# A change to a kernel

A Trainium2 kernel in Tile. Each change is traced through the code before it is run; then its result is given, and at the end why.

## The inputs

From the reference program:

~~~python
D_MODEL = 1024
BATCH = 1
SEQ = 256
DEPTH = 2
EPS = 1e-6
MLA_HEADS = 8
MLA_Q_LORA = 256
MLA_KV_LORA = 128
MLA_NOPE = 128
MLA_ROPE = 64
MLA_V = 128
MLA_QK = MLA_NOPE + MLA_ROPE
MLA_IN = MLA_Q_LORA + MLA_KV_LORA + MLA_ROPE
ROPE_THETA = 10000.0
Q_BLOCK = 128
MLSTM_HEADS = 8
MLSTM_V = D_MODEL // MLSTM_HEADS
MLSTM_QK = MLSTM_V // 2
MLSTM_QK_TOT = MLSTM_HEADS * MLSTM_QK
MLSTM_V_TOT = MLSTM_HEADS * MLSTM_V
MLSTM_IN = 2 * MLSTM_QK_TOT + MLSTM_V_TOT + D_MODEL + 2 * MLSTM_HEADS
MLSTM_CHUNK = 64
CONV_W = 4
GATE_CAP = 15.0
D_FF = 7 * D_MODEL // 2
N_EXPERTS = 8
TOP_K = 2
N_EVEN = (DEPTH + 1) // 2
N_ODD = DEPTH // 2
kernel_name = 'hybrid_mla_mlstm_moe_trunk'
~~~

The reference program's inputs, by name, type and shape:

~~~text
x: float32 [1, 256, 1024]
positions: int32 [1, 256]
norm_mix: float32 [2, 1024]
norm_ffn: float32 [2, 1024]
final_norm: float32 [1024]
mla_w_in: float32 [1, 1024, 448]
mla_q_norm: float32 [1, 256]
mla_w_qb: float32 [1, 256, 1536]
mla_kv_norm: float32 [1, 128]
mla_w_kvb: float32 [1, 128, 2048]
mla_w_out: float32 [1, 1024, 1024]
mlstm_w_in: float32 [1, 1024, 3088]
mlstm_conv_w: float32 [1, 4, 1024]
mlstm_conv_b: float32 [1, 1024]
mlstm_gate_b: float32 [1, 16]
mlstm_head_norm: float32 [1, 1024]
mlstm_w_out: float32 [1, 1024, 1024]
ffn_w_gate: float32 [1, 1024, 3584]
ffn_w_up: float32 [1, 1024, 3584]
ffn_w_down: float32 [1, 3584, 1024]
moe_router: float32 [1, 1024, 8]
moe_w_gate: float32 [1, 8, 1024, 3584]
moe_w_up: float32 [1, 8, 1024, 3584]
moe_w_down: float32 [1, 8, 3584, 1024]
~~~

## The kernel

This version passes the check below. Parts that the changes do not touch are left out, as marked.

~~~python
from contextlib import ExitStack
from functools import partial
import numpy as np
import concourse.bass as bass
import concourse.tile as tile
from concourse import mybir
from concourse.masks import make_identity
from concourse._compat import with_exitstack
F32 = mybir.dt.float32
F32R = mybir.dt.float32r
BF16 = mybir.dt.bfloat16
I32 = mybir.dt.int32
AF = mybir.ActivationFunctionType
OP = mybir.AluOpType
AX = mybir.AxisListType
P = 128
S = 256
NT = S // P
D = 1024
KB = D // P
EPS = 1e-6
HEADS = 8
Q_LORA, KV_LORA, NOPE, ROPE, VD = 256, 128, 128, 64, 128
QK = NOPE + ROPE
MLA_IN = Q_LORA + KV_LORA + ROPE
DFF = 3584
NCH = DFF // 512
NE = 8
MASKED = -1e30
SHIFT = 1000.0
TWO_PI = 6.283185307179586
NB_RAW = 10
NB_HI = 4
NB_LO = 4
AHEAD = 3
PUT_OFF = "put off"
# ... lines 37 to 43 stand in the diff
        m, e = np.frexp(rest)
        piece = float(np.ldexp(np.floor(m * 2**bits), e - bits))
        parts.append(piece)
        rest -= piece
    parts.append(float(np.float32(rest)))
    return parts
@with_exitstack
def trunk(ctx: ExitStack, tc: tile.TileContext, out, rope_inv, x, positions, norm_mix, norm_ffn,
          final_norm, mla_w_in, mla_q_norm, mla_w_qb, mla_kv_norm, mla_w_kvb, mla_w_out, mlstm_w_in,
          mlstm_w_gates, mlstm_conv_w, mlstm_conv_b, mlstm_gate_b, mlstm_head_norm, mlstm_w_out, ffn_w_gate,
          ffn_w_up, ffn_w_down, moe_w_gate, moe_w_up, moe_w_down, router_rows):
    nc = tc.nc
    one = ctx.enter_context(tc.tile_pool(name="one", bufs=1))
    weights = ctx.enter_context(tc.tile_pool(name="weights", bufs=1))
    big = ctx.enter_context(tc.tile_pool(name="big", bufs=1))
    work = ctx.enter_context(tc.tile_pool(name="work", bufs=2))
    psum = ctx.enter_context(tc.tile_pool(name="psum", bufs=1, space=bass.MemoryType.PSUM))
    count = [0]
    def uniq(name):
        count[0] += 1
        return f"{name}_{count[0]}"
    def const(shape, dtype, name):
        return one.tile(shape, dtype, name=name, tag=name)
    def bigt(shape, dtype, name):
        return big.tile(shape, dtype, name=uniq(name), tag="big", bufs=6)
    SINGLE = {"junk", "oh", "slots", "act0", "act1", "hid0", "hid1"}
    SHARED = {"lat": "hid", "qr": "act", "rope_u": "ye_hi", "rope_v": "ye_lo", "pr": "act", "pT": "hid", "conv": "hid",
# ... lines 71 to 77 stand in the diff
        if tag in turn:
            tag += str(turn[tag])
            turn[tag[:-1]] ^= both[0]
        return work.tile(shape, dtype, name=uniq(name), tag=tag, bufs=2 if tag not in SINGLE else 1)
    def ps(tag, shape, dtype=F32):
        return psum.tile(shape, dtype, name=uniq("ps_" + tag), tag=tag, bufs=4)
    def load(src, shape, key=None):
        if key in early:
            return early.pop(key)
        n = int(np.prod(shape[1:]))
        t = weights.tile([P, 2048], F32, name=uniq("raw"), tag="raw", bufs=NB_RAW)
        v = t[:, :n]
        if len(shape) == 3:
            v = v.rearrange("p (k c) -> p k c", k=shape[1])
        nc.sync.dma_start(v, src)
        return v
    early = {}
    put_off = []
    held = []
    chores = []
    begun = [False]
    def load_early(src, key):
        early[key] = bigt([P] + list(src.shape[1:]), F32, "early")
        nc.gpsimd.dma_start(early[key], src)
    def load_parts(e, c, i, tiles):
        early[e, c, i] = tiles
        for n, t in enumerate(tiles):
            nc.sync.dma_start(t, moe_w_down[e, 2 * c + i, :, n // 2, n % 2 * 512:(n % 2 + 1) * 512])
    class Stream:
        def __init__(self):
            self.items, self.ready, self.later, self.at = [], [], [], 0
        def piece(self, src, shape, use, after=None, key=None):
# ... lines 110 to 116 stand in the diff
                return split(v[:, 2 * j:2 * j + 2] if shape[1] == 4 else v[:, j], sub)
            self.items.append((partial(get, 0), lambda w: use(0, w), None))
            self.items.append((partial(get, 1), lambda w: use(1, w), after))
        def fill(self, upto, sub=nc.vector):
            while len(self.ready) < upto and self.at + len(self.ready) < len(self.items):
                self.ready.append(self.items[self.at + len(self.ready)][0](sub))
        def soon(self, n, f):
            self.later.append([n, f])
        def run(self):
            while self.at < len(self.items):
                last = len(self.items) - LAST
                self.fill(min(AHEAD + 1, last - self.at + 1) if self.at < last else AHEAD + 1)
                _, use, after = self.items[self.at]
                use(self.ready.pop(0))
                self.at += 1
# ... lines 132 to 138 left out
    def split(v, sub=nc.vector):
        vs = v if isinstance(v, list) else [v]
        shape = [P, 2, 512] if isinstance(v, list) else list(v.shape)
        n = int(np.prod(shape[1:]))
        hi = weights.tile([P, 1024], F32R, name=uniq("whi"), tag="whi", bufs=NB_HI)[:, :n]
        lo = weights.tile([P, 1024], F32R, name=uniq("wlo"), tag="wlo", bufs=NB_LO)[:, :n]
        if len(shape) == 3:
            hi = hi.rearrange("p (k c) -> p k c", k=shape[1])
            lo = lo.rearrange("p (k c) -> p k c", k=shape[1])
        if chores and begun[0]:
            chores.pop(0)()
        with ExitStack() as order:
            if held:
                for ins in held.pop(0):
                    order.enter_context(tc.issue_after(ins))
            for i, part in enumerate(vs):
                h, l = (hi[:, i], lo[:, i]) if isinstance(v, list) else (hi, lo)
                nc.scalar.copy(h, part)
                if sub == PUT_OFF:
                    put_off.append(partial(nc.vector.tensor_sub, l, part, h.bitcast(F32)))
                elif sub:
                    sub.tensor_sub(l, part, h.bitcast(F32))
        return hi, lo
    def mm3(o, l, r, start, stop):
        nc.tensor.matmul(o, l[0], r[0], start=start, stop=False)
        nc.tensor.matmul(o, l[0], r[1], start=False, stop=False)
        nc.tensor.matmul(o, l[1], r[0], start=False, stop=stop)
    def mm3s(terms):
        for o, l, r, start, _ in terms:
            nc.tensor.matmul(o, l[0], r[0], start=start, stop=False)
# ... lines 169 to 174 stand in the diff
    xv = x.rearrange("o (b p) d -> p (o b) d", p=P)
    nc.sync.dma_start(xs[:, 0], xv[:, 0])
    nc.sync.dma_start(xs[:, 1], xv[:, 1])
    PACKS = [("pack0", [(norm_mix[0:1].rearrange("l (b p) -> (l b) p", p=P), 8)]),
             ("pack1", [(mla_q_norm.rearrange("l (b p) -> (l b) p", p=P), 2), (mla_kv_norm, 1)]),
             ("pack2", [(norm_ffn.rearrange("l (b p) -> (l b) p", p=P), 16),
                        (norm_mix[1:2].rearrange("l (b p) -> (l b) p", p=P), 8),
                        (mlstm_conv_w.rearrange("o w (b p) -> (o w b) p", p=P), 32),
                        (mlstm_conv_b.rearrange("o (b p) -> (o b) p", p=P), 8),
                        (mlstm_head_norm.rearrange("o (b p) -> (o b) p", p=P), 8)])]
# ... lines 185 to 187 left out
    def load_pack(i, queue):
        name, parts = PACKS[i]
        n = sum(rows for _, rows in parts)
        pack = tmp([n, P], F32, name)
        at_row = 0
        for src, rows in parts:
            queue.dma_start(pack[at_row:at_row + rows], src)
            at_row += rows
        packs.append((pack, n))
    load_pack(0, nc.scalar)
    pos_i = tmp([NT, P], I32, "pos_i")
    nc.gpsimd.dma_start(pos_i, positions.rearrange("o (b p) -> (o b) p", p=P))
    inv = const([P, ROPE // 2], F32, "inv")
    nc.scalar.dma_start(inv, rope_inv.to_broadcast([P, ROPE // 2]))
    raw_in = [load(mla_w_in[i], [P, 4, MLA_IN]) for i in range(2)]
    load_pack(1, nc.sync)
    raw_qb = [load(mla_w_qb[0, k * P:(k + 1) * P], [P, HEADS * QK]) for k in range(2)]
    raw_kvb = load(mla_w_kvb[0], [P, HEADS * (NOPE + VD)])
    load_pack(2, nc.sync)
    gate_b = const([P, 2 * HEADS], F32, "gate_b")
    nc.gpsimd.dma_start(gate_b, mlstm_gate_b.to_broadcast([P, 2 * HEADS]))
    onesb = const([P, P], BF16, "onesb")
    nc.vector.memset(onesb, 1.0)
    def keep_warm(n):
        p = ps("b", [P, 512])
        for _ in range(n):
            nc.tensor.matmul(p, onesb, onesb[:, None, :].to_broadcast([P, 4, P]), start=True, stop=True)
    keep_warm(5)
    identb = const([P, P], BF16, "identb")
    nc.gpsimd.tensor_copy(identb, ident)
    tables = const([P, 512], F32, "tables")
    maskq = tables[:, 0:192].bitcast(BF16).rearrange("p (a c) -> p a c", a=3)
    masks = tables[:, 192:384].bitcast(BF16).rearrange("p (a c) -> p a c", a=3)
    for m, sign in ((maskq, 1), (masks, -1)):
        nc.gpsimd.memset(m, 0.0)
        for b in (0, 2):
            nc.gpsimd.affine_select(out=m[:, b], in_=m[:, b], compare_op=OP.is_ge, fill=MASKED, base=0,
                                    pattern=[[-sign, P]], channel_multiplier=sign)
    upto = tables[:, 384:512]
    nc.gpsimd.memset(upto, 1.0)
    nc.gpsimd.affine_select(out=upto, in_=upto, compare_op=OP.is_ge, fill=0.0, base=0,
                            pattern=[[1, P]], channel_multiplier=-1)
    ones = const([P, P], F32, "ones")
    nc.gpsimd.memset(ones, 1.0)
    beforeb = const([P, P], BF16, "beforeb")
    nc.gpsimd.memset(beforeb, 1.0)
    nc.gpsimd.affine_select(out=beforeb, in_=beforeb, compare_op=OP.is_gt, fill=0.0, base=0,
                            pattern=[[1, P]], channel_multiplier=-1)
    earlier = const([P, NE, NE], F32, "earlier")
    nc.gpsimd.memset(earlier, 1.0)
    nc.gpsimd.affine_select(out=earlier, in_=earlier, compare_op=OP.is_gt, fill=0.0, base=0,
                            pattern=[[1, NE], [-1, NE]], channel_multiplier=0)
    R = 32 + HEADS
    gg = const([P, NT, R], F32, "gg")
# ... lines 242 to 247 stand in the diff
    def to_columns(i, c0):
        pack, n = packs[i]
        p = ps("b", [P, n])
        nc.tensor.transpose(p, pack, ident[:n, :n])
        nc.vector.tensor_copy(col[:, c0:c0 + n], p)
    def gain(i):
        return col[:, i:i + 1]
    def rsqrt_steps(ssq, scales, name):
        n = ssq.shape[1]
        v = tmp([P, n], F32, name + "_v")
        y = tmp([P, n], F32, name + "_y")
        t = tmp([P, n], F32, name + "_t")
        yi = y.bitcast(I32)
        steps = [partial(nc.vector.tensor_scalar, v[:, a:b], ssq[:, a:b], 1.0 / width, EPS, op0=OP.mult, op1=OP.add)
                 for a, b, width in scales]
        steps += [partial(nc.vector.tensor_scalar, yi, v.bitcast(I32), 1, None, op0=OP.logical_shift_right),
                  partial(nc.vector.tensor_scalar, yi, yi, -1.0, float(0x5F3759DF), op0=OP.mult, op1=OP.add)]
        each = [slice(i, i + 1) for i in range(n)]
        if n <= NT:
            steps.append(partial(nc.vector.tensor_scalar, v, v, -0.5, None, op0=OP.mult))
        for _ in range(3):
            if n <= NT:
                steps += [partial(nc.vector.scalar_tensor_tensor, t[:, c], y[:, c], v[:, c], y[:, c],
                                  op0=OP.mult, op1=OP.mult) for c in each]
                steps += [partial(nc.vector.scalar_tensor_tensor, y[:, c], t[:, c], 1.5, y[:, c],
                                  op0=OP.add, op1=OP.mult) for c in each]
            else:
                steps += [partial(nc.vector.scalar_tensor_tensor, t, y, -0.5, y, op0=OP.mult, op1=OP.mult),
                          partial(nc.vector.tensor_mul, t, t, v),
                          partial(nc.vector.scalar_tensor_tensor, y, t, 1.5, y, op0=OP.add, op1=OP.mult)]
        return y, steps
    def rsqrt_pool(ssq, width, name):
        v, y, t = (tmp(list(ssq.shape), F32, name + part) for part in ("_v", "_y", "_t"))
        yi = y.bitcast(I32)
        nc.vector.tensor_scalar(v, ssq, 1.0 / width, EPS, op0=OP.mult, op1=OP.add)
        nc.vector.tensor_scalar(yi, v.bitcast(I32), 1, None, op0=OP.logical_shift_right)
        nc.vector.tensor_scalar(yi, yi, -1.0, float(0x5F3759DF), op0=OP.mult, op1=OP.add)
        nc.gpsimd.tensor_scalar(v, v, -0.5, None, op0=OP.mult)
        for _ in range(3):
            nc.gpsimd.tensor_mul(t, y, v)
            nc.gpsimd.tensor_mul(t, t, y)
            nc.gpsimd.tensor_scalar(t, t, 1.5, None, op0=OP.add)
            nc.gpsimd.tensor_mul(y, y, t)
        return y
    def rsqrt(ssq, scales, name):
        y, steps = rsqrt_steps(ssq, scales, name)
# ... lines 294 to 296 left out
    def square_sum(src, acc):
        junk = tmp([P, 1024], BF16, "junk")[:, :int(np.prod(src.shape[1:]))]
        nc.scalar.activation(junk, src, AF.Square, accum_out=acc)
    class Turned:
        def __init__(self, gain0):
            self.gain0, self.p = gain0, {}
        def turn(self, b, h):
            for k in range(4 * h, 4 * h + 4):
                if b == 0 and k % 2 == 0:
                    self.p[k // 2] = ps("a", [P, 2, S])
                nc.tensor.transpose(self.p[k // 2][:, k % 2, b * P:(b + 1) * P], xs[:, b, k * P:(k + 1) * P], ident)
        def parts(self, h):
            if h == 0:
                self.pair = bigt([P, KB, S], F32R, "xT_hi"), bigt([P, KB, S], F32R, "xT_lo")
            for k in (4 * h, 4 * h + 2, 4 * h + 1, 4 * h + 3):
                last = gain_split(self.pair[0][:, k:k + 1], self.pair[1][:, k:k + 1], self.p[k // 2][:, k % 2:k % 2 + 1],
                           self.gain0 + k)
            held[:] = [[(), last], [(), held[-1] if held else (), last, last]][h]
        def done(self, b, h):
            if h == 1:
                for bb in range(NT):
                    self.turn(bb, b)
                self.parts(b)
# ... lines 320 to 323 left out
        def rsqrt(self, name):
            return rsqrt(self.ssq, [(0, NT, D)], name)
    def gain_split(hi, lo, t, i):
        n = t.shape[1]
        for j in range(n):
            first = nc.scalar.activation(hi[:, j], t[:, j], AF.Copy, scale=gain(i + j))
            second = nc.vector.scalar_tensor_tensor(lo[:, j], t[:, j], gain(i + j), hi[:, j].bitcast(F32),
                                                    op0=OP.mult, op1=OP.subtract)
        return first.ins, second.ins
    def tok(pair, k, b):
        return pair[0][:, k, b * P:(b + 1) * P], pair[1][:, k, b * P:(b + 1) * P]
    def at(pair, *idx):
        return pair[0][idx], pair[1][idx]
    def add_to_x(p, b, h):
        nc.vector.tensor_add(xs[:, b, h * 512:(h + 1) * 512], p, xs[:, b, h * 512:(h + 1) * 512])
    def in_order():
        return tc.manual_schedule(engines={nc.tensor.engine, nc.vector.engine, nc.scalar.engine})
    class Out:
        def __init__(self, w, done=None):
            self.w, self.done = w, done
            self.acc = {(b, h): ps("b", [P, 512]) for b in range(NT) for h in range(2)}
        def weights(self, i):
            raw = load(self.w[i], [P, 2, D])
            return [split(raw[:, kk]) for kk in range(2)]
        def rows(self, i, pair, wps=None, between={}):
# ... lines 349 to 392 left out
    sin = const([P, NT, ROPE // 2], F32, "sin")
    cos = const([P, NT, ROPE // 2], F32, "cos")
# ... lines 395 to 397 left out
    for part in _parts_of_two_pi():
# ... lines 399 to 401 left out
    rx, more = rsqrt_steps(ssq, [(0, NT, D)], "mix0")
    steps += more
    def step(n=1):
        for _ in range(min(n, len(steps))):
# ... lines 406 to 438 left out
    nc.scalar.activation(cos, turns, AF.Sin, scale=-1.0, bias=half_pi)
# ... lines 440 to 468 left out
    r, more = rsqrt_steps(ssq, [(0, NT, Q_LORA), (NT, 2 * NT, KV_LORA)], "lat")
# ... lines 470 to 472 left out
    scale = QK ** -0.5
# ... lines 474 to 544 left out
    def heads_out(h2):
# ... lines 546 to 555 left out
        hi = tmp([P, 2, S], F32R, "hT_hi")
        lo = tmp([P, 2, S], F32R, "hT_lo")
# ... lines 558 to 560 left out
    for half in range(2):
# ... lines 562 to 585 left out
        for b in range(NT):
            p = ps("a", [P, 4, VD])
            mm3(p, tok(cT, 2, b), at(wkv4, slice(None), slice(None), slice(NOPE, NOPE + VD)), True, True)
            nc.scalar.activation(vt[:, b, half * 512:(half + 1) * 512].rearrange("p (h c) -> p h c", h=4), p, AF.Copy,
                                 scale=r[:, 2 + b:3 + b])
# ... lines 591 to 622 left out
    def dot(acc, a, b):
        junk = tmp([P, 1024], BF16, "junk")
# ... lines 625 to 630 left out
    x_wr = const([P, NT, NE], F32, "x_wr")
    piece = []
# ... lines 633 to 641 left out
    class Chunk:
        def __init__(self, aT, r, nb, wg, wu, wd, c, down, before):
# ... lines 644 to 646 left out
            for which, w in enumerate((wg, wu)):
                p = [ps("a", [P, 512]) for _ in range(nb)]
                for i in range(2):
                    raw = load(w[c, i], [P, 4, 512])
# ... lines 651 to 656 left out
                for b in range(nb):
# ... lines 658 to 661 left out
                    else:
                        hid = tmp([P, 512], F32, "hid")
# ... lines 664 to 667 left out
        def transposed(self, tags=("hT_hi", "hT_lo")):
            self.parts = parts = []
            for b in range(self.nb):
# ... lines 671 to 673 left out
                hi = tmp([P, 4, P], F32R, tags[0])
                lo = tmp([P, 4, P], F32R, tags[1])
# ... lines 676 to 678 left out
        def finish(self, i):
            raw = load(self.wd[2 * self.c + i], [P, 2, D])
# ... lines 681 to 690 left out
        for kk, h, b in order:
# ... lines 692 to 721 left out
    def by_channel(piece):
        p2 = [ps("a", [P, 2, S]) for _ in range(2)]
        for i in range(2):
            raw = load(mlstm_w_in[piece, i], [P, 4, 512])
# ... lines 726 to 733 left out
    def convolved(c, p):
        src = tmp([P, S], F32, "qks")
        nc.vector.tensor_mul(src, p, rb)
        cv = tmp([P, S], F32, "conv")
        nc.scalar.activation(cv, src, AF.Identity, scale=gain(COL_CW + 3 * 8 + c), bias=gain(COL_CB + c))
# ... lines 739 to 749 left out
    G = 2 * HEADS
# ... lines 751 to 757 left out
    gl = const([P, NT, G], F32, "gl")
# ... lines 759 to 765 left out
    nc.scalar.activation(gl, gl, AF.Tanh, scale=1.0 / 15.0)
    nc.vector.tensor_scalar(gl, gl, 15.0, None, op0=OP.mult)
    lf = const([P, NT, HEADS], F32, "lf")
    nc.scalar.activation(lf, gl[:, :, HEADS:], AF.Exp, scale=-1.0)
    nc.scalar.activation(lf, lf, AF.Ln, bias=1.0)
# ... lines 771 to 774 left out
    nF = const([P, NT, HEADS], F32, "nF")
# ... lines 776 to 783 left out
    Mr = tmp([R, S], F32, "Mr")
    nc.vector.tensor_tensor_scan(Mr, gr, gr, 0.0, op0=OP.max, op1=OP.max)
    nM = tmp([R, 3, P], F32R, "nM")
    for blocks, src in ((slice(0, 2), Mr), (slice(2, 3), Mr[:, P:])):
        n = src.shape[1] // P
        src = src.rearrange("p (a c) -> p a c", a=n)
# ... lines 790 to 795 left out
    floor = const([P, NT, HEADS], F32, "floor")
# ... lines 797 to 800 left out
    def by_token(c0):
        pv = [ps("a", [P, 512]) for _ in range(NT)]
        for i in range(2):
            raw = load(mlstm_w_in[c0 // 512, i], [P, 4, 512])
# ... lines 805 to 828 left out
    for h in range(HEADS):
# ... lines 830 to 838 left out
        part = slice((h % 2) * 64, (h % 2) * 64 + 64)
        qh, kh = qk[part, h // 2], qk[part, 4 + h // 2]
        nc.tensor.matmul(s[:, 0:2], kh[:, :P], qh, start=True, stop=True)
        nc.tensor.matmul(s[:, 2], kh[:, P:], qh[:, P:], start=True, stop=True)
        nc.vector.scalar_tensor_tensor(wts[h // 4][:, h % 4], s, 0.125, ex, op0=OP.mult, op1=OP.mult)
# ... lines 844 to 846 left out
    for h in range(HEADS):
# ... lines 848 to 853 left out
        nc.vector.scalar_tensor_tensor(dh, n[:, :, VD], -1.0, floor[:, :, h], op0=OP.mult, op1=OP.max)
# ... lines 855 to 857 left out
        hm.append(wt[:, 0:2])
# ... lines 859 to 864 left out
    og = bigt([P, NT, D], F32, "og")
    for h in range(2):
        pv = by_token(2048 + h * 512)
        for b in range(NT):
            nc.scalar.activation(og[:, b, h * 512:(h + 1) * 512], pv[b], AF.Sigmoid, scale=rx[:, b:b + 1])
    for e, c, i in EARLY[:3]:
        load_early(moe_w_down[e, 2 * c + i], (e, c, i))
    x_gain = bigt([P, NT, D], F32, "x_gain")
    ssq_h = const([P, 2, NT], F32, "ssq_h")
    lg = const([P, NT, NE], F32, "lg")
    gt = tmp([P, NT, NE, NE], F32, "gt")
    eq = tmp([P, NT, NE, NE], F32, "eq")
    rank = const([P, NT, NE], F32, "rank")
    sel = const([P, NT, NE], BF16, "sel")
    slot = const([P, NT, NE], F32, "slot")
    slots = tmp([P, S], F32, "slots")
    nc.gpsimd.iota(slots, pattern=[[1, S]], base=-int(SHIFT), channel_multiplier=0,
                   allow_small_or_imprecise_dtypes=True)
    gains = []
    for h in range(2):
        gains.append(tmp([P, 512], F32, ("ye_hi", "ye_lo")[h]))
        nc.gpsimd.dma_start(gains[h], norm_ffn[1:2, h * 512:(h + 1) * 512].to_broadcast([P, 512]))
    def times_gain(b, h):
        part = slice(h * 512, (h + 1) * 512)
        nc.vector.tensor_mul(x_gain[:, b, part], xs[:, b, part], gains[h])
    def square(b, h):
        square_sum(xs[:, b, h * 512:(h + 1) * 512], ssq_h[:, h, b:b + 1])
    def compare():
        full = [P, NE, NE]
        for b in range(NT):
            other = lg[:, b][:, None, :].to_broadcast(full)
            mine = lg[:, b][:, :, None].to_broadcast(full)
            nc.vector.tensor_tensor(gt[:, b], other, mine, op=OP.is_gt)
            nc.vector.tensor_tensor(eq[:, b], other, mine, op=OP.is_equal)
            nc.vector.tensor_mul(eq[:, b], eq[:, b], earlier)
        nc.vector.tensor_add(gt, gt, eq)
        nc.vector.tensor_reduce(rank, gt, axis=AX.X, op=OP.add)
        nc.vector.tensor_scalar(sel, rank, 2.0, None, op0=OP.is_lt)
    l_rows = ps("a", [2 * NE, S])
    def logit_rows(i, pair):
        for j in range(2):
            k = 2 * i + j
            for n in range(2):
                nc.tensor.matmul(l_rows, wo_pair[:, k].rearrange("p a e -> p (a e)"), pair[n][:, j],
                                 start=k + n == 0, stop=k == KB - 1 and n == 1)
        if i < HEADS // 2 - 1:
            return
        l_sb.append(tmp([2 * NE, S], F32, "ohT"))
        nc.scalar.copy(l_sb[0], l_rows)
    l_sb, l_p, pp = [], [], []
    def logits():
        l_p.append(ps("a", [P, NT, 2, NE]))
        for b in range(NT):
            nc.tensor.transpose(l_p[0][:, b].rearrange("p a c -> p (a c)"), l_sb[0][:, b * P:(b + 1) * P],
                                ident[:2 * NE, :2 * NE])
        nc.vector.tensor_add(lg, x_wr, l_p[0][:, :, 0])
        nc.vector.tensor_add(lg, lg, l_p[0][:, :, 1])
        compare()
    def places():
        pp.append(ps("a", [P, 3, NE]))
        p = pp[0]
        nc.tensor.matmul(p[:, 0], beforeb, sel[:, 0], start=True, stop=True)
        nc.tensor.matmul(p[:, 1], onesb, sel[:, 0], start=True, stop=False)
        nc.tensor.matmul(p[:, 1], beforeb, sel[:, 1], start=False, stop=True)
        nc.tensor.matmul(p[:, 2], onesb, sel[:, 0], start=True, stop=False)
        nc.tensor.matmul(p[:, 2], onesb, sel[:, 1], start=False, stop=True)
        nc.vector.scalar_tensor_tensor(slot, sel, -SHIFT, p[:, 0:2], op0=OP.mult, op1=OP.add)
        ohs.append(one_hot(0, 0))
        two_best()
    ohs = []
    is1 = const([P, NT, NE], F32, "is1")
    is2 = const([P, NT, NE], F32, "is2")
    top = const([P, 2, NT], F32, "top")
# ... lines 938 to 943 stand in the diff
        nc.vector.tensor_scalar(is1, rank, 0.0, None, op0=OP.is_equal)
# ... lines 945 to 958 stand in the diff
        square(b, h)
    out_mlstm = Out(mlstm_w_out, to_experts)
    while chores:
        chores.pop(0)()
    ys = []
    for h2 in range(HEADS // 2):
        t = ps("a", [P, 2, S])
        y = tmp([P, 2, NT, VD], F32, "y")
        for j in range(2):
            h = 2 * h2 + j
            for b in range(NT):
                nc.vector.scalar_tensor_tensor(y[:, j, b], hm[h][:, b], r[:, 2 * h + b:2 * h + b + 1],
                                               og[:, b, h * VD:(h + 1) * VD], op0=OP.mult, op1=OP.mult)
                nc.tensor.transpose(t[:, j, b * P:(b + 1) * P], y[:, j, b], ident)
        late = h2 == HEADS // 2 - 1
        hi = tmp([P, 2, S], F32R, "ye_hi" if late else "hT_hi")
        lo = tmp([P, 2, S], F32R, "ye_lo" if late else "hT_lo")
        gain_split(hi, lo, t, COL_HN + 2 * h2)
        ys.append((hi, lo))
        if h2:
            logit_rows(h2 - 1, ys[h2 - 1])
        if h2 == 1:
            out_mlstm.rows(0, ys[0])
    tokens, act, hid, hT, acc, frow = {}, {}, {}, {}, {}, []
    def expert_chunk(e, c):
# ... lines 984 to 1006 stand in the diff
            frow.append(bigt([P, D], F32, "frow"))
# ... lines 1008 to 1014 stand in the diff
                nc.tensor.transpose(t[:, j], h[:, j * P:(j + 1) * P], ident)
            hi = tmp([P, 4, P], F32R, "hT_hi")
            lo = tmp([P, 4, P], F32R, "hT_lo")
# ... lines 1018 to 1033 stand in the diff
        ye = []
        for h in range(2):
            hi = tmp([P, 512], F32R, "ye_hi")
            nc.scalar.copy(hi, acc[h])
            ye.append([hi])
        for h in range(2):
            lo = tmp([P, 512], F32R, "ye_lo")
            nc.vector.tensor_sub(lo, acc[h], ye[h][0].bitcast(F32))
            ye[h].append(lo)
        for h in range(2):
            for b in range(NT):
                moe.soon(1 + h, partial(scatter, e, h, b, ye[h]))
    def last_down(e, c):
        tiles, ye = [], []
        def get(h, kk, sub):
# ... lines 1049 to 1058 stand in the diff
            if h == 0:
                lo = tmp([P, 512], F32R, "ye_lo")
                nc.vector.tensor_sub(lo, acc[h], hi.bitcast(F32))
                ye.append((hi, lo))
            else:
                scattered(0, ye[0])
                scattered(1, (hi,))
        def scattered(h, ye):
            for b in range(NT):
                scatter(e, h, b, ye)
                to_final_norm(b, h)
        for h in range(2):
            for kk in range(2):
                moe.items.append((partial(get, h, kk), partial(use, h, kk), partial(half_summed, h) if kk else None))
    halves = [slice(0, 512), slice(512, 1024)]
    fin = []
    def to_final_norm(b, h):
        if not fin:
            fin.append(bigt([P, NT, D], F32, "fin"))
            fin.append([tmp([P, 2], F32, "fin_s") for _ in range(NT)])
        nc.scalar.activation(tmp([P, 512], BF16, "oh"), xs[:, b, halves[h]], AF.Square, accum_out=fin[1][b][:, h:h + 1])
        if h == 0:
            nc.gpsimd.tensor_mul(fin[0][:, b, halves[h]], xs[:, b, halves[h]], frow[0][:, halves[h]])
    def final_norm_out():
        ov = out.rearrange("o (b p) d -> p (o b) d", p=P)
        for b in range(NT):
            ssq, xg = fin[1][b], fin[0]
            both = tmp([P, 1], F32, "fin_b")
            nc.vector.tensor_add(both, ssq[:, 0:1], ssq[:, 1:2])
            r = rsqrt(both, [(0, 1, D)], "fin")
            nc.scalar.activation(xg[:, b, halves[0]], xg[:, b, halves[0]], AF.Copy, scale=r)
            nc.vector.scalar_tensor_tensor(xg[:, b, halves[1]], xs[:, b, halves[1]], r, frow[0][:, halves[1]],
                                           op0=OP.mult, op1=OP.mult)
            for part in halves:
                nc.sync.dma_start(ov[:, b, part], xg[:, b, part])
    def scatter(e, h, b, ye):
        ohT = tokens[e][1]
        p = ps("b", [P, 512])
        for n, part in enumerate(ye):
# ... lines 1098 to 1104 stand in the diff
            expert_chunk(e, c)
            if e + c:
                expert_down(*((e, c - 1) if c else (e - 1, NCH - 1)))
    expert_down(NE - 1, NCH - 1)
    last_down(NE - 1, NCH - 1)
    for e, c, i in EARLY[3:]:
        load_early(moe_w_down[e, 2 * c + i], (e, c, i))
    first = out_mlstm.weights(HEADS // 2 - 3)
    region = ExitStack()
    region.enter_context(in_order())
    nearly = out_mlstm.weights(HEADS // 2 - 2)
    out_mlstm.rows(HEADS // 2 - 3, ys[-3], first, {4: partial(logit_rows, HEADS // 2 - 1, ys[-1]), 6: logits})
    last = out_mlstm.weights(HEADS // 2 - 1)
    out_mlstm.rows(HEADS // 2 - 2, ys[-2], nearly, {2: places})
    moe.fill(1)
    out_mlstm.rows(HEADS // 2 - 1, ys[-1], last, {4: partial(moe.fill, 2, PUT_OFF)})
    load_parts(0, NCH - 2, 1, [tmp([P, 512], F32, tag) for tag in ("ye_hi", "ye_lo", "ye_hi", "ye_lo")])
    moe.fill(3, PUT_OFF)
    def their_weights():
        nc.gpsimd.tensor_mul(top[:, 1], top[:, 1], norm[0])
        nc.scalar.activation(top[:, 0], top[:, 1], AF.Sigmoid, scale=-1.0)
        nc.scalar.activation(top[:, 1], top[:, 1], AF.Sigmoid)
        nc.scalar.activation(warm, top[:, 1], AF.Silu)
    def combine_weights():
        for b in range(NT):
# ... lines 1130 to 1135 stand in the diff
        for b in range(NT):
            nc.tensor.transpose(t[:, b * P:(b + 1) * P], oh[:, b], ident)
        nc.scalar.copy(ohT, t)
        return ohT
    def scales(oh):
        p = ps("a", [P, 1])
        for b in range(NT):
            nc.tensor.matmul(p, oh[:, b], norm[0][:, b:b + 1], start=b == 0, stop=b == NT - 1)
        scale = tmp([P, 1], F32, "scale")
# ... lines 1145 to 1160 stand in the diff
    tokens[0] = [pair, None, None]
    ssq = tmp([P, NT], F32, "moe_s")
    nc.vector.tensor_add(ssq, ssq_h[:, 0], ssq_h[:, 1])
# ... lines 1164 to 1181 stand in the diff
    rv = nc.values_load(over[0:1, 0:1], min_val=0, max_val=1)
    xg = bigt([P, KB, P], F32, "xg")
    with tc.If(rv > 0):
        for e in range(NE):
            oh = one_hot(e, P)
            ohT, scale = by_slot(oh, F32), scales(oh)
            for k4 in range(2):
                nc.vector.tensor_copy(xg[:, 4 * k4:4 * k4 + 4], gathered(oh, k4))
            acc = [ps("b", [P, 512]) for _ in range(2)]
            for c in range(NCH):
                gu = []
                for w in (moe_w_gate[e], moe_w_up[e]):
                    p = ps("a", [P, 512])
                    for i in range(2):
                        raw = load(w[c, i], [P, 4, 512])
                        for kk in range(4):
                            nc.tensor.matmul(p, xg[:, 4 * i + kk], raw[:, kk], start=i + kk == 0, stop=i + kk == 4)
                    gu.append(p)
                a = tmp([P, 512], F32, "act")
                nc.scalar.activation(a, gu[0], AF.Silu, scale=scale)
                hid = tmp([P, 512], F32, "hid")
                nc.vector.scalar_tensor_tensor(hid, gu[1], scale, a, op0=OP.mult, op1=OP.mult)
                t = ps("a", [P, 4, P])
                for j in range(4):
                    nc.tensor.transpose(t[:, j], hid[:, j * P:(j + 1) * P], ident)
                hT = tmp([P, 4, P], F32, "hT_hi")
                nc.vector.tensor_copy(hT, t)
                for i in range(2):
                    raw = load(moe_w_down[e, 2 * c + i], [P, 2, D])
                    for h in range(2):
                        for kk in range(2):
                            j = 2 * i + kk
                            nc.tensor.matmul(acc[h], hT[:, j], raw[:, kk, h * 512:(h + 1) * 512],
                                             start=c == 0 and j == 0, stop=c == NCH - 1 and j == 3)
            for h in range(2):
                ye = tmp([P, 512], F32, "ye_hi")
                nc.scalar.copy(ye, acc[h])
                for b in range(NT):
                    p = ps("a", [P, 512])
                    nc.tensor.matmul(p, ohT[:, b * P:(b + 1) * P], ye, start=True, stop=True)
                    xo = xs[:, b, h * 512:(h + 1) * 512]
                    nc.vector.scalar_tensor_tensor(xo, p, cw[:, b, e:e + 1], xo, op0=OP.mult, op1=OP.add)
# ... lines 1224 to 1229 left out
def _by_rows(w, n):
    w = np.asarray(w)
    return w.reshape(w.shape[:-2] + (-1, n, P, w.shape[-1])).swapaxes(-3, -2)
def _by_chunks(w):
    w = np.asarray(w)
    w = w.reshape(w.shape[:-2] + (2, 4, P, -1, 512))
    lead = w.ndim - 5
    return w.transpose(tuple(range(lead)) + tuple(lead + a for a in (3, 0, 2, 1, 4)))
def _laid_out(inputs):
    gates = np.asarray(inputs["mlstm_w_in"])[0, :, 3072:]
    out = {name: inputs[name] for name in _AS_THEY_ARE}
    out.update(mla_w_in=_by_rows(inputs["mla_w_in"][0], 4), mla_w_out=_by_rows(inputs["mla_w_out"][0], 2),
               mlstm_w_in=_by_chunks(np.asarray(inputs["mlstm_w_in"])[0, :, :3072]),
               mlstm_w_gates=gates.reshape(KB, P, 2 * HEADS).swapaxes(0, 1), mlstm_w_out=_by_rows(inputs["mlstm_w_out"][0], 2),
               ffn_w_gate=_by_chunks(inputs["ffn_w_gate"][0]), ffn_w_up=_by_chunks(inputs["ffn_w_up"][0]),
               ffn_w_down=_by_rows(inputs["ffn_w_down"][0], 2), moe_w_gate=_by_chunks(inputs["moe_w_gate"][0]),
               moe_w_up=_by_chunks(inputs["moe_w_up"][0]), moe_w_down=_by_rows(inputs["moe_w_down"][0], 2))
    return {name: np.ascontiguousarray(a) for name, a in out.items()}
def kernel(**inputs):
# ... lines 1249 to 1254 left out
    args = {"rope_inv": nc.dram_tensor("rope_inv_dram", inv.shape, F32, kind="ExternalInput").ap()}
    for name, a in _laid_out(inputs).items():
        arrays[f"{name}_dram"] = a
        args[name] = nc.dram_tensor(f"{name}_dram", a.shape, mybir.dt.from_np(a.dtype), kind="ExternalInput").ap()
    rows = np.ascontiguousarray(np.swapaxes(inputs["moe_router"][0], 0, 1))
    arrays["router_rows_dram"] = rows
    args["router_rows"] = nc.dram_tensor("router_rows_dram", rows.shape, F32, kind="ExternalInput").ap()
    args["out"] = nc.dram_tensor("out_dram", (1, S, D), F32, kind="ExternalOutput").ap()
# ... lines 1263 to 1266 left out
~~~

## The check

Each version is built for the chip and then run in the instruction-level simulator with its race detector on. The run must end, and the outputs must be finite and agree with the reference within bounds. A version can fail by a data race, a semaphore race, a deadlock, NaN or inf, wrong values, a read of memory that it has not written, or a refusal by the build. The simulator fills memory that was never written with NaN and refuses most reads of bytes that still belong to an earlier tile. Tile gives a tile its slot at its first write; tiles of one tag take their slots in the order in which the code first writes them, while other ready work may be reordered; a deadlock over slots is found when the kernel is built. The race detector takes semaphore waits and drains, with what follows from them, as order. Queue order serves between TensorE's matmuls and transposes, except in the row-tile case below; on another engine it does not order a compute instruction's write after an earlier compute instruction's read, whatever the distance. It also counts as data races, when nothing orders them, two engines on one PSUM bank and 32-partition quadrant, reads included; two matmuls from different row tiles of one tiling mode into one bank and quadrant; and two Pool instructions in which different Q7 cores both read or both write the same 16 partitions, the cores being counted from each operand's start partition. A wait on an engine's compute instruction covers its earlier compute instructions. Most reads of SBUF or PSUM bytes last written under another tensor's name are refused, padding included.

## Change 1, to the kernel above

~~~diff
--- before.py
+++ after.py
@@ -37,7 +37,12 @@
 LAST = 10
 T_LAG = 2
 T_LAST = 1
-EARLY = (4, 0, 0), (4, 0, 1), (0, 1, 1), (6, 0, 0)
+EARLY = (0, 2, 0), (0, 2, 1), (0, 1, 1), (0, 3, 0)
+WIDE = (True, False, True, False, True, False, True, False)
+N = 64
+def _ranks():
+    wide, narrow = [iter(r) for r in (range(sum(WIDE)), range(sum(WIDE), len(WIDE)))]
+    return [next(wide if w else narrow) for w in WIDE]
 def _parts_of_two_pi():
     parts, rest = [], TWO_PI
     for bits in (8, 8, 8):
@@ -71,7 +76,7 @@
               "qks": "act", "y": "hid", "pack0": "hT_hi", "pack1": "hT_lo", "pack2": "ye_hi", "pos_i": "oh",
               "pos_f": "slots", "ang": "ohT", "turns": "ohT", "gt": "oh", "eq": "ohT", "raw_g": "ohT", "rg": "ohT",
               "kr": "ohT", "cx": "oh", "rows": "hT_hi", "rb": "slots", "g_rows": "oh", "nM": "ye_hi", "gr": "ohT",
-              "Mr": "ohT"}
+              "Mr": "ohT", "oh_r": "junk"}
     turn, both = {"act": 0, "hid": 0}, [1]
     def tmp(shape, dtype, name):
         tag = SHARED.get(name, name)
@@ -110,7 +115,7 @@
             raw = []
             def get(j, sub):
                 if not raw:
-                    raw.append(load(src, shape, key))
+                    raw.append(load(None if key in early else src(), shape, key))
                 v = raw[0]
                 if isinstance(v, list):
                     return [w.rearrange("p a c -> p (a c)") for w in split(v[2 * j:2 * j + 2], sub)]
@@ -169,6 +174,11 @@
             nc.tensor.matmul(o, l[1], r[0], start=False, stop=False)
         for o, l, r, _, stop in terms:
             nc.tensor.matmul(o, l[0], r[1], start=False, stop=stop)
+    def mm2s(terms):
+        for o, l, r, start, _ in terms:
+            nc.tensor.matmul(o, l, r[0], start=start, stop=False)
+        for o, l, r, _, stop in terms:
+            nc.tensor.matmul(o, l, r[1], start=False, stop=stop)
     ident = const([P, P], F32, "ident")
     make_identity(nc, ident)
     xs = const([P, NT, D], F32, "xs")
@@ -242,6 +252,9 @@
     nc.gpsimd.memset(gg, 0.0)
     pick = const([R, HEADS], F32R, "pick")
     nc.gpsimd.tensor_add(pick, ident[:R, :HEADS], ident[:R, 32:32 + HEADS])
+    by_place = const([P, NE], F32, "by_place")
+    for n, rank_there in enumerate(_ranks()):
+        nc.gpsimd.memset(by_place[:, n:n + 1], float(rank_there))
     half_pi = const([P, 1], F32, "half_pi")
     nc.gpsimd.memset(half_pi, TWO_PI / 4)
     col = const([P, NCOL], F32, "col")
@@ -938,6 +951,14 @@
     tt = const([P, NT, NE], F32, "tt")
     cw = const([P, NT, NE], F32, "cw")
     most = const([P, 1], F32, "most")
+    cnt = one.tile([P, NT, NE], F32, name="cnt", tag="lf")
+    few = one.tile([P, 4, NE], F32, name="few", tag="gl")
+    place = one.tile([P, NE, NE], F32, name="place", tag="cos")
+    slot_at = one.tile([P, NT, NE], F32, name="slot_at", tag="nF")
+    cw_at = one.tile([P, NT, NE], F32, name="cw_at", tag="floor")
+    ids = one.tile([P, NE], I32, name="ids", tag="x_wr")
+    twice = one.tile([P, N], F32, name="twice", tag="sin")
+    nc.gpsimd.tensor_add(twice, ident[:, :N], ident[:, N:])
     over = const([1, 1], I32, "over")
     warm = const([P, NT], F32, "warm")
     def two_best():
@@ -945,14 +966,59 @@
         nc.vector.tensor_scalar(is2, rank, 1.0, None, op0=OP.is_equal)
         nc.vector.tensor_reduce(top[:, 0], lg, axis=AX.X, op=OP.max)
         nc.vector.tensor_mul(tt, lg, is2)
-        nc.vector.tensor_reduce(most, pp[0][:, 2], axis=AX.X, op=OP.max)
+        nc.vector.tensor_copy(cnt[:, 0], pp[0][:, 2])
+        nc.vector.tensor_copy(cnt[:, 1], pp[0][:, 2])
         nc.vector.tensor_reduce(top[:, 1], tt, axis=AX.X, op=OP.add)
-        nc.vector.tensor_scalar(over, most[0:1], float(P), None, op0=OP.is_gt)
         nc.vector.tensor_sub(top[:, 1], top[:, 1], top[:, 0])
     def one_hot(e, base):
         oh = tmp([P, NT, P], F32, "oh")
         for b in range(NT):
             nc.vector.tensor_scalar(oh[:, b], slots[:, base:base + P], slot[:, b, e:e + 1], None, op0=OP.is_equal)
+        return oh
+    def expert_places():
+        nc.vector.memset(cnt[:, 1, 0:1], SHIFT)
+        full = [P, NE, NE]
+        other, mine = cnt[:, 1][:, None, :].to_broadcast(full), cnt[:, 1][:, :, None].to_broadcast(full)
+        more = tmp([P, 2, NE, NE], F32, "Mr")
+        nc.vector.tensor_tensor(more[:, 0], other, mine, op=OP.is_gt)
+        nc.vector.tensor_tensor(more[:, 1], other, mine, op=OP.is_equal)
+        nc.vector.tensor_mul(more[:, 1], more[:, 1], earlier)
+        nc.vector.tensor_add(more[:, 0], more[:, 0], more[:, 1])
+        nc.vector.tensor_reduce(few[:, 0], more[:, 0], axis=AX.X, op=OP.add)
+        nc.vector.tensor_tensor(place, by_place[:, :, None].to_broadcast(full), few[:, 0][:, None, :].to_broadcast(full),
+                                op=OP.is_equal)
+        nc.vector.tensor_scalar(few[:, 1], slots[:, :NE], SHIFT, None, op0=OP.add)
+        nc.vector.tensor_mul(more[:, 0], place, few[:, 1][:, None, :].to_broadcast(full))
+        nc.vector.tensor_reduce(few[:, 2], more[:, 0], axis=AX.X, op=OP.add)
+        nc.vector.tensor_copy(ids, few[:, 2])
+    def at_places(dst, src):
+        full = [P, NT, NE, NE]
+        each = tmp(full, F32, "Mr")
+        nc.vector.tensor_tensor(each, place[:, None].to_broadcast(full), src[:, :, None].to_broadcast(full), op=OP.mult)
+        nc.vector.tensor_reduce(dst, each, axis=AX.X, op=OP.add)
+    def slots_at_places():
+        at_places(slot_at, slot)
+        nc.vector.tensor_scalar(few[:, 3], few[:, 0], sum(WIDE) - 0.5, float(P - N), op0=OP.is_ge, op1=OP.mult)
+        nc.vector.tensor_add(slot, slot, few[:, 3][:, None, :].to_broadcast([P, NT, NE]))
+        nc.vector.tensor_add(cnt[:, 0], cnt[:, 0], few[:, 3])
+        nc.vector.tensor_reduce(most, cnt[:, 0], axis=AX.X, op=OP.max)
+        nc.vector.tensor_scalar(over, most[0:1], float(P), None, op0=OP.is_gt)
+    def expert_at(n):
+        if n == 0:
+            return 0
+        if not numbers:
+            numbers.extend(nc.values_load_multi_w_load_instructions(
+                ids[0:1, :], engines=[nc.sync.engine], min_val=0, max_val=NE - 1,
+                skip_runtime_bounds_check_because="a sum of expert numbers of which one alone is taken")[1])
+        return numbers[n]
+    numbers = []
+    def one_hot_at(n):
+        oh = tmp([P, NT, P], F32, "oh")
+        m = P if WIDE[n] else N
+        for b in range(NT):
+            nc.vector.tensor_scalar(oh[:, b].rearrange("p (a c) -> p a c", c=m),
+                                    slots[:, None, :m].to_broadcast([P, P // m, m]), slot_at[:, b, n:n + 1], None,
+                                    op0=OP.is_equal)
         return oh
     def to_experts(b, h):
         times_gain(b, h)
@@ -984,23 +1050,37 @@
         for w, after in ((moe_w_gate, gated), (moe_w_up, upped)):
             p = []
             for i in range(2):
-                moe.piece(w[e, c, i], [P, 4, 512], partial(inner, e, i, p),
+                moe.piece(lambda w=w, i=i: w[expert_at(e), c, i], [P, 4, 512], partial(inner, e, i, p),
                           partial(after, e, c, p) if i else None)
     def inner(e, i, p, j, w):
         if i + j == 0:
             p.append(ps("a", [P, 512]))
         xg = tokens[e][0]
         k = 4 * i + 2 * j
+        if not WIDE[e]:
+            mm2s([(p[0], xg[:, k + kk], at(w, slice(None), kk), k + kk == 0, k + kk == KB - 1) for kk in range(2)])
+            return
         mm3s([(p[0], (xg[:, 0, k + kk], xg[:, 1, k + kk]), at(w, slice(None), kk), k + kk == 0, k + kk == KB - 1)
               for kk in range(2)])
     def gated(e, c, p):
         act[e, c] = tmp([P, 512], F32, "act")
-        nc.scalar.activation(act[e, c], p[0], AF.Silu, scale=tokens[e][2])
+        if WIDE[e]:
+            nc.scalar.activation(act[e, c], p[0], AF.Silu, scale=tokens[e][2])
+        else:
+            nc.scalar.copy(act[e, c], p[0])
         if c == 3 and e + 1 < NE:
-            oh = one_hot(e + 1, 0)
-            pair = bigt([P, 2, KB, P], F32R, "xg")
+            oh = one_hot_at(e + 1)
+            if WIDE[e + 1]:
+                pair = bigt([P, 2, KB, P], F32R, "xg")
+                parts, moving = (pair[:, 0], pair[:, 1]), oh
+            else:
+                pair = bigt([P, KB, P], F32R, "xg")
+                parts = pair[:, :, :N], pair[:, :, N:]
+                moving = tmp([P, NT, N], F32, "oh_r")
+                for b in range(NT):
+                    nc.vector.tensor_scalar(moving[:, b], oh[:, b, :N], norm[0][:, b:b + 1], None, op0=OP.mult)
             for k4 in range(2):
-                moe.soon(2 + 2 * k4, partial(gather, oh, pair, k4))
+                moe.soon(2 + 2 * k4, partial(gather, moving, parts, k4))
             tokens[e + 1] = [pair, None, None]
             moe.soon(6, partial(of_slots, e + 1, oh))
         elif c == 3:
@@ -1008,7 +1088,23 @@
             nc.gpsimd.dma_start(frow[0], final_norm[None, :].to_broadcast([P, D]))
     def upped(e, c, p):
         h = tmp([P, 512], F32, "hid")
-        nc.vector.scalar_tensor_tensor(h, p[0], tokens[e][2], act.pop((e, c)), op0=OP.mult, op1=OP.mult)
+        a = act.pop((e, c))
+        if WIDE[e]:
+            nc.vector.scalar_tensor_tensor(h, p[0], tokens[e][2], a, op0=OP.mult, op1=OP.mult)
+        else:
+            nc.scalar.copy(h, p[0])
+        def both_parts():
+            t = ps("a", [P, 2, 4, N])
+            for n, src in enumerate((a, h)):
+                for j in range(4):
+                    nc.tensor.matmul(t[:, n, j], src[:, j * P:(j + 1) * P], twice, start=n + j == 0, stop=n + j == 4)
+            pair = tmp([P, 4, P], F32R, "hT_hi")
+            hid = tmp([P, 2, 4, N], F32, "hT_lo")
+            nc.scalar.activation(hid[:, 0], t[:, 0], AF.Silu)
+            nc.vector.tensor_mul(hid[:, 1], t[:, 1], hid[:, 0])
+            nc.scalar.copy(pair[:, :, :N], hid[:, 1])
+            nc.vector.tensor_sub(pair[:, :, N:], hid[:, 1], pair[:, :, :N].bitcast(F32))
+            hT[e, c] = pair
         def transposed():
             t = ps("a", [P, 4, P])
             for j in range(4):
@@ -1018,16 +1114,20 @@
             nc.scalar.copy(hi, t)
             nc.vector.tensor_sub(lo, t, hi.bitcast(F32))
             hT[e, c] = hi, lo
-        moe.soon(T_LAST if (e, c) == (NE - 1, NCH - 1) else T_LAG, transposed)
+        moe.soon(T_LAST if (e, c) == (NE - 1, NCH - 1) else T_LAG, transposed if WIDE[e] else both_parts)
     def expert_down(e, c):
         for i in range(1 if (e, c) == (NE - 1, NCH - 1) else 2):
-            moe.piece(moe_w_down[e, 2 * c + i], [P, 2, D], partial(outer, e, c, i),
+            moe.piece(lambda i=i: moe_w_down[expert_at(e), 2 * c + i], [P, 2, D], partial(outer, e, c, i),
                       partial(summed, e) if i and c == NCH - 1 else None, (e, c, i))
     def outer(e, c, i, j, w):
         k = 2 * i + j
         for h in range(2):
             if c + k == 0:
                 acc[h] = ps("b", [P, 512])
+        if not WIDE[e]:
+            mm2s([(acc[h], hT[e, c][:, k], at(w, slice(None), slice(h * 512, h * 512 + 512)),
+                   c + k == 0, c == NCH - 1 and k == 3) for h in range(2)])
+            return
         mm3s([(acc[h], at(hT[e, c], slice(None), k), at(w, slice(None), slice(h * 512, h * 512 + 512)),
                c + k == 0, c == NCH - 1 and k == 3) for h in range(2)])
     def summed(e):
@@ -1049,10 +1149,13 @@
             if not tiles:
                 tiles.extend([tables] + [tmp([P, 512], F32, tag) for tag in ("act1", "hid1", "junk")])
                 for n, t in enumerate(tiles):
-                    nc.sync.dma_start(t, moe_w_down[e, 2 * c + 1, :, n % 2, n // 2 * 512:(n // 2 + 1) * 512])
+                    nc.sync.dma_start(t, moe_w_down[expert_at(e), 2 * c + 1, :, n % 2, n // 2 * 512:(n // 2 + 1) * 512])
             return split(tiles[2 * h + kk], sub)
         def use(h, kk, w):
-            mm3(acc[h], at(hT[e, c], slice(None), 2 + kk), w, False, kk == 1)
+            if WIDE[e]:
+                mm3(acc[h], at(hT[e, c], slice(None), 2 + kk), w, False, kk == 1)
+            else:
+                mm2s([(acc[h], hT[e, c][:, 2 + kk], w, False, kk == 1)])
         def half_summed(h):
             hi = tmp([P, 512], F32R if h == 0 else F32, "ye_hi")
             nc.scalar.copy(hi, acc[h])
@@ -1098,7 +1201,7 @@
             nc.tensor.matmul(p, ohT[:, b * P:(b + 1) * P] if part.dtype == F32R else ohT[:, b * P:(b + 1) * P].bitcast(F32),
                              part, start=n == 0, stop=n == len(ye) - 1)
         xo = xs[:, b, h * 512:(h + 1) * 512]
-        nc.vector.scalar_tensor_tensor(xo, p, cw[:, b, e:e + 1], xo, op0=OP.mult, op1=OP.add)
+        nc.vector.scalar_tensor_tensor(xo, p, cw_at[:, b, e:e + 1], xo, op0=OP.mult, op1=OP.add)
     moe = Stream()
     for e in range(NE):
         for c in range(NCH):
@@ -1130,6 +1233,7 @@
             nc.vector.tensor_scalar(cw[:, b], is1[:, b], top[:, 0, b:b + 1], None, op0=OP.mult)
         for b in range(NT):
             nc.vector.scalar_tensor_tensor(cw[:, b], is2[:, b], top[:, 1, b:b + 1], cw[:, b], op0=OP.mult, op1=OP.add)
+        at_places(cw_at, cw)
     def by_slot(oh, dtype):
         ohT = tmp([P, S], dtype, "ohT")
         t = ps("a", [P, S])
@@ -1145,16 +1249,16 @@
         nc.scalar.copy(scale, p)
         return scale
     def gathered(oh, k4):
-        t = ps("a", [P, 4, P])
+        t = ps("a", [P, 4, oh.shape[2]])
         for b in range(NT):
             for j in range(4):
                 k = 4 * k4 + j
                 nc.tensor.matmul(t[:, j], x_gain[:, b, k * P:(k + 1) * P], oh[:, b],
                                  start=b + j == 0, stop=b == NT - 1 and j == 3)
         return t
-    def gather(oh, pair, k4):
+    def gather(oh, parts, k4):
         t = gathered(oh, k4)
-        hi, lo = pair[:, 0, 4 * k4:4 * k4 + 4], pair[:, 1, 4 * k4:4 * k4 + 4]
+        hi, lo = [part[:, 4 * k4:4 * k4 + 4] for part in parts]
         nc.scalar.copy(hi, t)
         nc.vector.tensor_sub(lo, t, hi.bitcast(F32))
     pair = bigt([P, 2, KB, P], F32R, "xg")
@@ -1164,18 +1268,21 @@
     norm = [rsqrt_pool(ssq, D, "moe")]
     both[0] = 0
     turn.update(act=1, hid=1)
-    load_parts(2, 0, 0, [tables] + [tmp([P, 512], F32, tag) for tag in ("act", "hid", "junk")])
+    load_parts(0, 1, 0, [tables] + [tmp([P, 512], F32, tag) for tag in ("act", "hid", "junk")])
     turn.update(act=0, hid=0)
-    gather(ohs[0], pair, 0)
+    first_parts = pair[:, 0], pair[:, 1]
+    gather(ohs[0], first_parts, 0)
     while put_off:
         put_off.pop(0)()
-    gather(ohs[0], pair, 1)
+    gather(ohs[0], first_parts, 1)
     moe.fill(4)
     their_weights()
     def of_slots(e, oh):
-        tokens[e][1:] = by_slot(oh, F32R), scales(oh)
+        tokens[e][1:] = by_slot(oh, F32R), scales(oh) if WIDE[e] else None
     moe.soon(3, partial(of_slots, 0, ohs[0]))
+    moe.soon(4, expert_places)
     moe.soon(5, combine_weights)
+    moe.soon(9, slots_at_places)
     moe.run()
     region.close()
     final_norm_out()
~~~

### Trace

1. The diff, in order.
 - `EARLY` keys become four pieces of expert 0. `WIDE`, `N`=64 and `_ranks` are new.
 - `oh_r` joins tag `junk`.
 - `piece` takes a callable source.
 - `mm2s` is added.
 - `by_place` is filled by Pool memsets.
 - New tiles `cnt, few, place, slot_at, cw_at, ids, twice` sit in tags `lf, gl, cos, nF, floor, x_wr, sin`.
 - `two_best` copies counts out of `pp[0]`.
 - New helpers are `expert_places`, `at_places` (tag `ohT`), `slots_at_places`, `expert_at` (SP registers) and `one_hot_at`.
 - `inner`, `gated`, `upped`, `outer` and `last_down` get a narrow branch. `both_parts` uses PSUM tag `a` and `hT_hi`/`hT_lo`.
 - `scatter` reads `cw_at`.
 - `gathered`/`gather` are widened.
 - `load_parts(2,0,0)` becomes `(0,1,0)`, and two `soon` calls are added.

2. Do the reused `one` tags fit, and are their old tiles finished? Floats per partition: `cnt` 16 in `lf` 16, `few` 32 in `gl` 32, `place` 64 in `cos` 64, `slot_at` 16 in `nF` 16, `cw_at` 16 in `floor` 16, `ids` 8 in `x_wr` 16, `twice` 64 in `sin` 64. The latest printed reader of an old tile is `nc.vector.tensor_add(lg, x_wr, ...)` in `logits`, and `ids` is first written in `expert_places`, after it. `floor` ends in the head loop. No new tile is read before it is written: `cnt[:, 0]` and `cnt[:, 1]` are both copied, `few[:, 0..3]` each have a writer, and `place`, `slot_at`, `cw_at`, `ids` and `twice` are written whole. The reuse is ordered by slot release.

3. Are the places right? `_ranks()` gives [0,4,1,5,2,6,3,7]. `cnt[:,1,0:1]` becomes 1000, so expert 0 has rank 0 and lands at place 0, matching `return 0` and `one_hot(0, 0)`. `earlier[a,b]` is 1 for b<a, which breaks ties uniquely, so ranks form a permutation. `place[n,e] = by_place[n]==rank[e]`. `few[:,1]` is `slots[:, :8]+1000` = 0..7, and the reduction gives expert numbers, exact in fp32 and then int32. The actual count of expert 0 survives in `cnt[:,0]`. These values are sound.

4. Is overflow covered? Narrow means rank ≥ 3.5, so `few[:,3]` is 64. `slot` then rises by 64, and `one_hot(e, P)` catches original slots 64 upward. A narrow expert's count is at most 512/5, about 102, so 102+64 stays below 256. `over` tests count+64 > 128, the same as count > 64. `at_places(slot_at, slot)` runs before the addition on the in-order vector engine. An unselected token keeps a nonnegative slot and matches no value in −1000..−745. No token is lost or doubled.

5. Are the 4-D operands of `at_places` legal? They have a partition dim plus three free dims: place steps (0,8,1), src (8,0,1). The Trainium skill's page on DVE scalar operands names the tensor_tensor layout as three 3-D patterns, and its SBUF page keeps the partition count apart from the element steps. Three free dims fit.

6. Narrow arithmetic. `one_hot_at` with m=64 views `oh[:, b]` as [P,2,64], so both halves hold the same one-hot. `moving` is the first half times norm. `gathered` gives t[P,4,64], 1 KiB, one bank. The hi goes to columns 0..63 of `pair`, and lo to 64..127. `mm2s` then gives p rows 0..63 = hi·w and rows 64..127 = lo·w. `twice` is identity plus identity, so `src.T @ twice` sums both halves into 64 columns. Later acc rows again hold hi and lo parts, and the duplicated `ohT` sums them in `scatter`. The norm is already in, so `tokens[e][2]` may be None. The sums come out right.

7. Does `both_parts` keep the PSUM rules? t is 2·4·64·4 = 2048 bytes, one bank. `start` is true only at n=j=0, and `stop` only at n=1, j=3. The first clears the bank's bits, and the seven others find their columns clear and overwrite, which the Trainium skill's PSUM page gives as an allowed idiom. ScalarE reads `t[:,0]`. VectorE's read of `t[:,1]` also needs `hid[:,0]`, so the two engines' reads are ordered. The multiply has one PSUM input. ScalarE fills `pair[:, :, :N]` before VectorE subtracts it. This closes on data dependences.

8. Can the longer life of `act` deadlock its single slot `act0`? For a narrow place it is held until two items after `upped`. Per chunk the items are 4 gate, 4 up, 4 down. The release falls inside the downs, while the next `gated` comes at the end of the following 4 gate items. For the last chunk T_LAST is 1. `hT_hi` holds one pair for pending downs and one new pair, within two slots. No cycle appears here.

9. `ohT`, two slots: expert 0's is written at lag 3 and stays until its scatters. `more` (lag 4), `each` (5) and `each` (9) take the other slot one after another, each released by its reduction. At c==3 plus 6 items, `by_slot` for place 1 takes it. Slots come from a free pool, so this advances.

10. `big`, six slots, at the gather for place 1 during chunk 3: `x_gain`, `xg` of expert 0, early (0,2,0), (0,2,1), (0,3,0), and the new `xg`, six in all. (0,1,1) was consumed by the downs after chunk 2. Before the change, three early tiles lived there as well. `junk` is held by `load_parts(0,1,0)` until those same downs, before `oh_r` at chunk 3. `last_down` takes it after the gather for place 7. Allocation works out.

11. Registers: the first nonzero `expert_at` call is in the fill for place 1, long after `ids` at lag 4. All dynamic sources are loaded by `nc.sync`, matching `engines=[nc.sync.engine]`. Early keys skip `src()`, and all belong to expert 0. `last_down` also uses `nc.sync`. The interior of `values_load_multi_w_load_instructions` is not printed. The lambdas bind w and i, while e and c are parameters.

12. Pool additions: `by_place` memsets and `twice` start at partition 0, in SBUF, so each core stays in its own 16 partitions. `cnt` copies leave PSUM through VectorE. These are legal.

13. Weighing: no fault was found on any schedule. The riskiest new access is the SP register read of `ids` feeding the DRAM offsets. It closes on `nc.vector.tensor_copy(ids, few[:, 2])`, a tracked write long before it, with values 0..7. The remaining doubt is that unprinted load call and the closely filled slots. A pass is forecast.

Verdict before the run: it passes the check (chance of passing: 77 in 100).

### Result

The version passed the check. It also gave the right result on a Trainium2 chip.

## Why change 1 passed

A near version deadlocked:

~~~text
DeadlockException: Deadlock detected!
Tile xg_1002_4727 (needed by I-4761, InstTensorCopy from kernel.py::1262) is waiting for a slot of tag 'big' of pool 'big' (bufs=6); all of that tag's slots are held by early_799_3849, early_800_3851, early_801_3853, early_834_4000, x_gain_802_3855, xg_870_4182.
Tile raw_1092_5101 (needed by I-5102, InstDMACopy from kernel.py::97) is waiting for a slot of tag 'raw' of pool 'weights' (bufs=10); all of that tag's slots are held by raw_1018_4806, raw_1028_4842, raw_1034_4865, raw_1039_4887, raw_1055_4954, raw_1063_4985, raw_1069_5008, raw_1074_5030, raw_1081_5055, raw_1086_5077.
[cut]
~~~

From that version to this one:

~~~diff
--- before.py
+++ after.py
@@ -38,5 +38,5 @@
 T_LAG = 2
 T_LAST = 1
-EARLY = (0, 2, 0), (0, 2, 1), (0, 3, 0), (0, 3, 1)
+EARLY = (0, 2, 0), (0, 2, 1), (0, 1, 1), (0, 3, 0)
 WIDE = (True, False, True, False, True, False, True, False)
 N = 64
@@ -1269,5 +1269,5 @@
     both[0] = 0
     turn.update(act=1, hid=1)
-    load_parts(0, 1, 1, [tables] + [tmp([P, 512], F32, tag) for tag in ("act", "hid", "junk")])
+    load_parts(0, 1, 0, [tables] + [tmp([P, 512], F32, tag) for tag in ("act", "hid", "junk")])
     turn.update(act=0, hid=0)
     first_parts = pair[:, 0], pair[:, 1]
~~~

The tightest place is tag `big`, with `bufs=6`. Place 1's `pair = bigt([P, KB, P], F32R, "xg")` is first written by `gather`, queued by `moe.soon(2 + 2 * k4, ...)` from the c==3 gate, so it runs among chunk 3's up items. The loop puts `expert_down(e, c - 1)` after `expert_chunk(e, c)`, so (0,2,0), (0,2,1) and (0,3,0) still have reads to come there. With `x_gain` and expert 0's `xg` they hold five slots, and the new `xg` takes the sixth.

`EARLY` keeps it so: its remaining piece (0,1,1) is read by the downs of chunk 1, which follow chunk 2 and precede chunk 3.

The near version had (0,3,1) instead, read only for the downs that follow chunk 4's gate and up, at most a few items ahead of them. Its message shows the result: four `early` tiles, `x_gain_802_3855` and `xg_870_4182` hold all six slots, and `xg_1002_4727` waits. The reads that would free them come later in the stream, whose engines run under `in_order()`. The wait on tag `raw` is likely the stream behind it stalling. The deciding rule is the code's `bufs=6` with Tile's slot allocation, and the message confirms it.

The trace in hindsight. The forecast was right. Step 10 decided it: its list of six `big` tiles, with (0,1,1) already read, is exactly the margin that the near version overran. Step 4 is false in one number: "at most 512/5, about 102". Expert 0 is pinned to rank 0 whatever its count, so a rank-4 expert is bounded only by ranks 1 to 3 and itself: 512/4 = 128. Its conclusion survives, as 128+64 = 192 is below 256. Step 11 rested on the unprinted inside of `values_load_multi_w_load_instructions`; the pass in the simulator and the right result on the chip settle that call here, and the doubt over the full slots.

To carry over. When a change alters which prefetched tiles share a slot-limited tag, list that tag's live tiles at each later allocation, using the order in which the stream consumes them: here the downs run one chunk behind the gate and up items.
